# ScalarE schedule of the expert-score (`u`) stage: order of bank emptying and weight splitting, and placement of the gate exponential

A Trainium2 kernel in raw Bass, reviewed for correctness before it was run.

## The reference

~~~python
import math
import jax, jax.numpy as jnp
from jax import lax
import numpy as np
D_MODEL = 1024
BATCH = 1
SEQ = 256
DEPTH = 2
CHUNK = 64
N_MIXERS = 2
N_CONV_LAYERS = (DEPTH + 1) // 2
N_MLA_LAYERS = DEPTH // 2
CONV_WIDTH = 31
MLA_HEADS = 8
MLA_NOPE = 128
MLA_ROPE = 64
MLA_V = 128
MLA_Q_RANK = 384
MLA_KV_RANK = 256
ROPE_THETA = 10000.0
Q_BLOCK = 128
PEER_HEADS = 8
PEER_N_KEYS = 128
PEER_N_EXPERTS = PEER_N_KEYS * PEER_N_KEYS
PEER_D_QUERY = 256
PEER_TOPK = 16
PEER_TOKEN_BLOCK = 128
LN_EPS = 1e-5
RMS_EPS = 1e-6
DEEPNORM_ALPHA = (2 * DEPTH) ** 0.25
DEEPNORM_BETA = (8 * DEPTH) ** -0.25
kernel_name = 'hybrid_conv_mla_peer_deepnorm'
def layer_norm(x, g, b):
    xf = x.astype(jnp.float32)
    mu = jnp.mean(xf, axis=-1, keepdims=True)
    var = jnp.mean(jnp.square(xf - mu), axis=-1, keepdims=True)
    y = (xf - mu) * lax.rsqrt(var + LN_EPS)
    return (y * g.astype(jnp.float32) + b.astype(jnp.float32)).astype(x.dtype)
def rms_norm(x, g):
    xf = x.astype(jnp.float32)
    y = xf * lax.rsqrt(jnp.mean(jnp.square(xf), axis=-1, keepdims=True) + RMS_EPS)
    return (y * g.astype(jnp.float32)).astype(x.dtype)
def rope_tables(positions):
    inv = 1.0 / (ROPE_THETA ** (jnp.arange(0, MLA_ROPE, 2, dtype=jnp.float32) / MLA_ROPE))
    ang = positions.astype(jnp.float32)[..., None] * inv
    return jnp.cos(ang), jnp.sin(ang)
def rotary(t, cos, sin):
    half = t.shape[-1] // 2
    t1, t2 = t[..., :half], t[..., half:]
    cos = cos.astype(t.dtype)
    sin = sin.astype(t.dtype)
    return jnp.concatenate([t1 * cos - t2 * sin, t2 * cos + t1 * sin], axis=-1)
def conv_module(x, w_in, b_in, w_dw, b_dw, ln_g, ln_b, w_out, b_out):
    h = x @ w_in + b_in
    a, gate = jnp.split(h, 2, axis=-1)
    h = a * jax.nn.sigmoid(gate)
    h = lax.conv_general_dilated(
        h, w_dw[:, None, :], window_strides=(1,), padding=[(CONV_WIDTH - 1, 0)],
        dimension_numbers=('NWC', 'WIO', 'NWC'), feature_group_count=D_MODEL) + b_dw
    h = jax.nn.silu(layer_norm(h, ln_g, ln_b))
    return h @ w_out + b_out
def mla_mixer(x, cos, sin, w_in, q_norm, kv_norm, w_uq, w_uk, w_uv, w_out):
    B, S, _ = x.shape
    c = x @ w_in
    c_q = rms_norm(c[..., :MLA_Q_RANK], q_norm)
    c_kv = rms_norm(c[..., MLA_Q_RANK:MLA_Q_RANK + MLA_KV_RANK], kv_norm)
    k_rope = rotary(c[..., MLA_Q_RANK + MLA_KV_RANK:], cos, sin)
    q = (c_q @ w_uq).reshape(B, S, MLA_HEADS, MLA_NOPE + MLA_ROPE)
    q_nope = q[..., :MLA_NOPE]
    q_rope = rotary(q[..., MLA_NOPE:], cos[:, :, None, :], sin[:, :, None, :])
    k_nope = (c_kv @ w_uk).reshape(B, S, MLA_HEADS, MLA_NOPE)
    v = (c_kv @ w_uv).reshape(B, S, MLA_HEADS, MLA_V)
    scale = (MLA_NOPE + MLA_ROPE) ** -0.5
    nb = S // Q_BLOCK
    key_chunk = jnp.arange(S) // CHUNK
    def to_blocks(t):
        return t.reshape(B, nb, Q_BLOCK, *t.shape[2:]).swapaxes(0, 1)
    def attend(args):
        qn, qr, start = args
        s = (jnp.einsum('bqhd,bkhd->bhqk', qn, k_nope)
             + jnp.einsum('bqhr,bkr->bhqk', qr, k_rope)).astype(jnp.float32) * scale
        q_chunk = (start + jnp.arange(Q_BLOCK)) // CHUNK
        mask = key_chunk[None, :] <= q_chunk[:, None]
        s = jnp.where(mask, s, jnp.finfo(jnp.float32).min)
        p = jax.nn.softmax(s, axis=-1).astype(v.dtype)
        return jnp.einsum('bhqk,bkhd->bqhd', p, v)
    starts = jnp.arange(nb, dtype=jnp.int32) * Q_BLOCK
    o = lax.map(attend, (to_blocks(q_nope), to_blocks(q_rope), starts))
    o = o.swapaxes(0, 1).reshape(B, S, MLA_HEADS * MLA_V)
    return o @ w_out
def peer(x, w_q, sub_keys, u, v):
    B, S, D = x.shape
    T = B * S
    xt = x.reshape(T, D)
    q = (xt @ w_q).reshape(T, PEER_HEADS, 2, PEER_D_QUERY // 2)
    s = jnp.einsum('thpd,pnd->thpn', q, sub_keys).astype(jnp.float32)
    sv, si = lax.top_k(s, PEER_TOPK)
    cand = sv[:, :, 0, :, None] + sv[:, :, 1, None, :]
    cv, ci = lax.top_k(cand.reshape(T, PEER_HEADS, PEER_TOPK * PEER_TOPK), PEER_TOPK)
    i1 = jnp.take_along_axis(si[:, :, 0, :], ci // PEER_TOPK, axis=-1)
    i2 = jnp.take_along_axis(si[:, :, 1, :], ci % PEER_TOPK, axis=-1)
    experts = (i1 * PEER_N_KEYS + i2).reshape(T, PEER_HEADS * PEER_TOPK)
    gates = jax.nn.softmax(cv, axis=-1).reshape(T, PEER_HEADS * PEER_TOPK).astype(x.dtype)
    nb = T // PEER_TOKEN_BLOCK
    def expert_block(args):
        xb, eb, gb = args
        ub = jnp.take(u, eb, axis=0)
        a = jax.nn.gelu(jnp.einsum('td,tkd->tk', xb, ub), approximate=False) * gb
        vb = jnp.take(v, eb, axis=0)
        return jnp.einsum('tk,tkd->td', a, vb)
    y = lax.map(expert_block, (xt.reshape(nb, PEER_TOKEN_BLOCK, D),
                               experts.reshape(nb, PEER_TOKEN_BLOCK, -1),
                               gates.reshape(nb, PEER_TOKEN_BLOCK, -1)))
    return y.reshape(B, S, D)
def setup_inputs(seed: int = 0) -> dict:
    key = jax.random.key(seed)
    ks = jax.random.split(key, 32)
    f32 = jnp.float32
    D, L, Lc, Lm = D_MODEL, DEPTH, N_CONV_LAYERS, N_MLA_LAYERS
    nrm = lambda k, shape, s: jax.random.normal(k, shape, f32) * s
    gain = lambda k, shape: 1.0 + 0.02 * jax.random.normal(k, shape, f32)
    x = jax.random.normal(ks[0], (BATCH, SEQ, D), f32)
    offsets = jax.random.randint(ks[1], (BATCH, 1), 0, 4096, dtype=jnp.int32)
    positions = offsets + jnp.arange(SEQ, dtype=jnp.int32)[None, :]
    return {
        'x': x,
        'positions': positions,
        'conv_w_in': nrm(ks[2], (Lc, D, 2 * D), D ** -0.5),
        'conv_b_in': nrm(ks[3], (Lc, 2 * D), 0.02),
        'conv_w_dw': nrm(ks[4], (Lc, CONV_WIDTH, D), CONV_WIDTH ** -0.5),
        'conv_b_dw': nrm(ks[5], (Lc, D), 0.02),
        'conv_ln_g': gain(ks[6], (Lc, D)),
        'conv_ln_b': nrm(ks[7], (Lc, D), 0.02),
        'conv_w_out': nrm(ks[8], (Lc, D, D), D ** -0.5 * DEEPNORM_BETA),
        'conv_b_out': nrm(ks[9], (Lc, D), 0.02),
        'mla_w_in': nrm(ks[10], (Lm, D, MLA_Q_RANK + MLA_KV_RANK + MLA_ROPE), D ** -0.5),
        'mla_q_norm': gain(ks[11], (Lm, MLA_Q_RANK)),
        'mla_kv_norm': gain(ks[12], (Lm, MLA_KV_RANK)),
        'mla_w_uq': nrm(ks[13], (Lm, MLA_Q_RANK, MLA_HEADS * (MLA_NOPE + MLA_ROPE)), MLA_Q_RANK ** -0.5),
        'mla_w_uk': nrm(ks[14], (Lm, MLA_KV_RANK, MLA_HEADS * MLA_NOPE), MLA_KV_RANK ** -0.5),
        'mla_w_uv': nrm(ks[15], (Lm, MLA_KV_RANK, MLA_HEADS * MLA_V), MLA_KV_RANK ** -0.5 * DEEPNORM_BETA),
        'mla_w_out': nrm(ks[16], (Lm, MLA_HEADS * MLA_V, D), (MLA_HEADS * MLA_V) ** -0.5 * DEEPNORM_BETA),
        'peer_w_q': nrm(ks[17], (L, D, PEER_HEADS * PEER_D_QUERY), D ** -0.5),
        'peer_sub_keys': nrm(ks[18], (L, 2, PEER_N_KEYS, PEER_D_QUERY // 2), (PEER_D_QUERY // 2) ** -0.5),
        'peer_u': nrm(ks[19], (L, PEER_N_EXPERTS, D), D ** -0.5),
        'peer_v': nrm(ks[20], (L, PEER_N_EXPERTS, D), DEEPNORM_BETA),
        'ln1_g': gain(ks[21], (L, D)),
        'ln1_b': nrm(ks[22], (L, D), 0.02),
        'ln2_g': gain(ks[23], (L, D)),
        'ln2_b': nrm(ks[24], (L, D), 0.02),
    }
def reference(x, positions, conv_w_in, conv_b_in, conv_w_dw, conv_b_dw, conv_ln_g, conv_ln_b,
              conv_w_out, conv_b_out, mla_w_in, mla_q_norm, mla_kv_norm, mla_w_uq, mla_w_uk,
              mla_w_uv, mla_w_out, peer_w_q, peer_sub_keys, peer_u, peer_v,
              ln1_g, ln1_b, ln2_g, ln2_b):
    cos, sin = rope_tables(positions)
    for i in range(DEPTH):
        j = i // N_MIXERS
        if i % N_MIXERS == 0:
            mix = conv_module(x, conv_w_in[j], conv_b_in[j], conv_w_dw[j], conv_b_dw[j],
                              conv_ln_g[j], conv_ln_b[j], conv_w_out[j], conv_b_out[j])
        else:
            mix = mla_mixer(x, cos, sin, mla_w_in[j], mla_q_norm[j], mla_kv_norm[j],
                            mla_w_uq[j], mla_w_uk[j], mla_w_uv[j], mla_w_out[j])
        x = layer_norm(DEEPNORM_ALPHA * x + mix, ln1_g[i], ln1_b[i])
        ff = peer(x, peer_w_q[i], peer_sub_keys[i], peer_u[i], peer_v[i])
        x = layer_norm(DEEPNORM_ALPHA * x + ff, ln2_g[i], ln2_b[i])
    return x
_drawn_inputs = setup_inputs
def setup_inputs(seed=0):
    import zlib
    import numpy as np
    out = dict(_drawn_inputs(seed))
    spreads = {}
    factors = {'mla_q_norm': 8.0, 'mla_kv_norm': 8.0}
    for name, (base, spread) in spreads.items():
        noise = np.random.default_rng([zlib.crc32(name.encode()), seed]).standard_normal(out[name].shape)
        drawn = base * np.exp(spread * noise) if base else spread * noise
        out[name] = __import__('jax').numpy.asarray(drawn.astype(out[name].dtype))
    for name, factor in factors.items():
        out[name] = (out[name] * factor).astype(out[name].dtype)
    return out
~~~

## The kernel before

This version passed the check below.

Parts that the change does not touch are left out, as marked.

~~~python
from contextlib import ExitStack
import concourse.bass as bass
from concourse import mybir
F32 = mybir.dt.float32
F32R = mybir.dt.float32r
F16 = mybir.dt.float16
I32 = mybir.dt.int32
U32 = mybir.dt.uint32
ACT = mybir.ActivationFunctionType
ALU = mybir.AluOpType
AX = mybir.AxisListType
P = 128
D = 1024
T = 256
HALVES = T // P
KD = D // P
DEPTH = 2
ALPHA = float((2 * DEPTH) ** 0.25)
LN_EPS = 1e-5
RMS_EPS = 1e-6
TAPS = 31
PAD = TAPS - 1
ROW = PAD + T + 2
HEADS = 8
NOPE, ROPE = 128, 64
Q_RANK, KV_RANK = 384, 256
KQ, KKV = Q_RANK // P, KV_RANK // P
CHUNK = 64
SCALE = float((NOPE + ROPE) ** -0.5)
MASKED = -1e30
PH = 8
NKEYS = 128
TOPK = 16
HP = 2 * PH
LOWEST = -3.0e38
RING = 3
SPLIT = 80
BATCH = 8
BATCHES = T // BATCH
ROUNDS = BATCHES // 2
WIDTHS = [(0, SPLIT), (SPLIT, NKEYS)]
GATE_SCALE = 2.0 ** 15
assert RING * ROUNDS == NKEYS - SPLIT
STREAM = [("conv_in", 2 * KD), ("conv_out", KD), ("wq0", HP), ("u0", NKEYS), ("v0", NKEYS),
          ("mla_in", KQ + KKV + 2), ("mla_out", KD), ("wq1", HP), ("u1", NKEYS), ("v1", NKEYS)]
FIRST, BLOCKS = {}, {}
_g = 0
for _name, _n in STREAM:
    FIRST[_name], BLOCKS[_name] = _g, _n
    _g += _n
TOTAL = _g
LOW_BY = []
_cuts = [(0, "pool"), (FIRST["conv_out"] + RING, "vector")]
for _l in range(DEPTH):
    _cuts += [(FIRST[f"wq{_l}"], "pool"), (FIRST[f"wq{_l}"] + RING, "vector")]
    _cuts += [(FIRST[f"u{_l}"] + RING, "pool"), (FIRST[f"v{_l}"] + RING * (ROUNDS + 1), "vector")]
    if _l == 0:
        _cuts += [(FIRST["mla_in"], "pool")]
_made = {"pool": 0, "vector": 0}
for _i, (_a, _who) in enumerate(_cuts):
    _b = _cuts[_i + 1][0] if _i + 1 < len(_cuts) else TOTAL
    LOW_BY.append((_a, _b, _who, _made[_who]))
    _made[_who] += _b - _a
PROJECTED = {"conv_in": 0, "wq0": 2 * KD, "u0": 2 * KD + HP, "mla_in": 2 * KD + HP + NKEYS}
PROJECTED["wq1"] = PROJECTED["mla_in"] + BLOCKS["mla_in"]
PROJECTED["u1"] = PROJECTED["wq1"] + HP
PARTS = 2
PART = KD // PARTS
SPLITS_BEFORE = [PARTS + KD + HALVES * PARTS * _n for _n in range(2 * DEPTH - 1)]
C_BIN, C_BDW, C_LNG, C_LNB, C_TAPS = 0, 2 * KD, 3 * KD, 4 * KD, 5 * KD
CONV_COLS = 5 * KD + KD * TAPS
M_QN, M_KVN, M_FREQ = 0, KQ, KQ + KKV
MLA_COLS = KQ + KKV + 1
LN_ROWS = [3, 2, 2, 2]
def low_parts(a, b):
    for lo, hi, who, made in LOW_BY:
        if max(a, lo) < min(b, hi):
            yield max(a, lo), min(b, hi), who, made - lo
def in_threes(eng, a, b, body):
    rounds = (b - a) // RING
    if rounds >= 2:
        with eng.Fori(0, rounds) as i:
            for r in range(RING):
                body(i, a + r)
        a += RING * rounds
    for g in range(a, b):
        body(0, g)
def in_rounds(eng, a, rounds, body):
    for r in range(RING):
        body(0, 0, a + r, r)
    with eng.Fori(0, rounds - 2) as i:
        for r in range(RING):
            body(i, 1, a + RING + r, r)
    for r in range(RING):
        body(0, rounds - 1, a + RING * (rounds - 1) + r, r)
def program(nc, x_rows, x_cols, positions, conv_par, mla_par, ln_par, keys, w_uq, w_uk, w_uv,
            blocks, out):
    with ExitStack() as ctx:
        def sb(name, shape, dtype=F32):
            return ctx.enter_context(nc.sbuf_tensor(name, shape, dtype))
        def sem(name):
            return ctx.enter_context(nc.semaphore(name))
        big = sb("big", [P, NKEYS, T])
        raw = sb("raw", [P, RING, D])
        high = sb("high", [P, RING, D], F32R)
        low = sb("low", [P, RING, D], F32R)
        xT_high = sb("xT_high", [P, KD, T], F32R)
        xT_low = sb("xT_low", [P, KD, T], F32R)
        x = sb("x", [P, HALVES, D])
        aux = sb("aux", [P, 3 * D])
        iota = sb("iota", [P, P])
        ident = sb("ident", [P, P])
        ones = sb("ones", [P, P])
        chosenT = sb("chosenT", [P, 4, T], F16)
        iota_b = sb("iota_b", [P, P * BATCH], F16)
        onehot2 = sb("onehot2", [P, P * BATCH], F16)
        warm = sb("warm", [P, 1])
        stats = sb("stats", [P, 64])
        work = ctx.enter_context(nc.psum_tensor("work", [P, 4, 512], F32))
        y = ctx.enter_context(nc.psum_tensor("y", [P, 4, 512], F32))
        def room(slot, width, dtype=None):
            flat = big[:].rearrange("p b t -> p (b t)")[:, slot * T:slot * T + width]
            return flat if dtype is None else flat.bitcast(dtype)
        xT_in = room(0, KD * T).rearrange("p (k t) -> p k t", k=KD)
        conv_p = room(8, CONV_COLS)
        value = room(44, KD * T).rearrange("p (k t) -> p k t", k=KD)
        value_gate = room(52, KD * T).rearrange("p (k t) -> p k t", k=KD)
        padded = room(14, KD * ROW).rearrange("p (k t) -> p k t", k=KD)
        conv = room(24, KD * T).rearrange("p (k t) -> p k t", k=KD)
        squares = room(32, KD * T).rearrange("p (k t) -> p k t", k=KD)
        mean_c, var_c, std_c, rstd_c = (room(40 + n, T) for n in range(4))
        keysT = room(73, 2 * NKEYS).rearrange("p (s n) -> p s n", s=2)
        queryT = room(112, HP * T).rearrange("p (j t) -> p j t", j=HP)
        scores = room(96, HALVES * HP * NKEYS).rearrange("p (j n) -> p j n", n=NKEYS)
        top_v = room(80, HALVES * HP * TOPK)
        top_i = room(82, HALVES * HP * TOPK)
        cand_v = room(84, HALVES * PH * TOPK)
        cand_i = room(85, HALVES * PH * TOPK, U32)
        rank1_u, rank2_u = room(86, T, U32), room(87, T, U32)
        rank1, rank2 = room(88, T), room(89, T)
        sel_v = [room(90, TOPK), room(90, 2 * TOPK)[:, TOPK:]]
        sel_i = [room(91, TOPK, U32), room(91, 2 * TOPK, U32)[:, TOPK:]]
        row_a, row_b = [room(92, T), room(86, T)], [room(93, T), room(87, T)]
# ... lines 144 to 175 left out
        low_made = {"pool": sem("low_made_by_pool"), "vector": sem("low_made_by_vector")}
        block_used = sem("block_used")
        emptied = sem("emptied")
        xT_in_ok = [sem(f"xT_input_in_{part}") for part in range(PARTS)]
# ... lines 180 to 208 left out
        score_ok = sem("scores_copied")
        expo_in = sem("gates_centred")
        expo_ok = sem("gates_exponentiated")
        chosen_ok = sem("experts_chosen")
        chosen_mm = sem("chosen_transposed")
        chosenT_ok = sem("chosen_copied")
# ... lines 215 to 240 left out
        waits_taken = sem("waits_taken")
        def g_of(i, c):
            return i * RING + c
        def wait_apart(eng, semaphore, value):
# ... lines 245 to 261 left out
        def _(sp):
# ... lines 263 to 278 left out
            for name, _ in STREAM:
                a = max(FIRST[name], RING)
                for lo, hi, who, offset in low_parts(a - RING, end_of[name] - RING):
                    def one(i, c):
                        wait_apart(sp, high_made, g_of(i, c - RING + 1))
                        wait_apart(sp, low_made[who], g_of(i, c - RING + 1 + offset))
                        load(name, i, c)
                    in_threes(sp, lo + RING, hi + RING, one)
            for h in range(HALVES):
                sp.wait_ge(x_ready, 2 * (2 * DEPTH - 1) + h + 1)
                sp.dma_start(out[h], x[:, h, :]).then_inc(out_ok, 16)
            sp.wait_ge(out_ok, 16 * HALVES)
        def make_low(eng, ops, who, i, c):
            slot = c % RING
            eng.wait_ge(high_made, g_of(i, c + 1))
            ops.tensor_tensor(low[:, slot, :], raw[:, slot, :], high[:, slot, :].bitcast(F32),
                              ALU.subtract).then_inc(low_made[who], 1)
        @block.gpsimd
        def _(pool):
            def low_stage(a, b):
                in_threes(pool, a, b, lambda i, c: make_low(pool, nc.gpsimd, "pool", i, c))
            nc.gpsimd.iota(iota[:], [[1, P]], base=0, channel_multiplier=0,
                           allow_small_or_imprecise_dtypes=True).then_inc(consts, 1)
# ... lines 302 to 320 left out
        def _(pe):
            def wait_low(who, offset, i, c):
                pe.wait_ge(low_made[who], g_of(i, c + 1 + offset))
            def project_block(name, who, offset, i, c, splits=None):
                first = FIRST[name]
                wait_low(who, offset, i, c)
                if not (c < first + RING):
                    pe.wait_ge(emptied, g_of(i, c - RING + 1 - first + PROJECTED[name]))
                s = c % RING
                for k in range(KD):
# ... lines 331 to 333 left out
                    for n, (w, m) in enumerate(((high, xT_high), (high, xT_low), (low, xT_high))):
                        mm = nc.tensor.matmul(work[:, s, 0:T], w[:, s, cols], m[:, k, :],
                                              start=(k == 0 and n == 0),
                                              stop=(k == KD - 1 and n == 2))
                mm.then_inc(block_used, 1)
            def project(name, blocks=None, splits=None, skip=0):
                first = FIRST[name]
                for lo, hi, who, offset in low_parts(first + skip, first + (blocks or BLOCKS[name])):
                    def one(i, c):
                        project_block(name, who, offset, i, c)
                    head = min(hi, first + RING)
                    for g in range(lo, head):
                        project_block(name, who, offset, 0, g, splits if g == first else None)
                    in_threes(pe, max(lo, head), hi, one)
            def combine_block(a_slot, s, start, stop, halves=range(HALVES)):
                for h in halves:
# ... lines 350 to 355 left out
                if HALVES - 1 in halves:
                    mm.then_inc(block_used, 1)
                return mm
            def combine_last(a_slots, g0):
# ... lines 360 to 405 left out
            for layer in range(DEPTH):
# ... lines 407 to 493 left out
                for h in range(HALVES):
                    for j in range(HP):
# ... lines 496 to 500 left out
                        if j % 4 == 3:
                            mm.then_inc(score_mm, 1)
                project(f"u{layer}", SPLIT)
                pe.wait_ge(chosen_ok, layer + 1)
                for q in range(3):
                    for h in range(HALVES):
# ... lines 507 to 510 left out
                def spread(phase, i, n, q):
# ... lines 512 to 517 left out
                    per_bank = BATCH // banks.shape[1]
                    one = token_parts(onehots[:, q, 0, 0:(hi - lo) * BATCH])
                    for t in range(BATCH):
                        for part in range(2):
                            mm = nc.tensor.matmul(banks[:, t // per_bank, t % per_bank, :],
                                                  token_parts(onehots[:, q, 1 + part, :])[:, t, :],
                                                  one[:, t, :], start=(part == 0), stop=(part == 1))
                    mm.then_inc(spread_ok, 1)
                (_, _, who, offset), = low_parts(FIRST[f"u{layer}"] + SPLIT, end_of[f"u{layer}"])
                def project_round(i, n, c, r):
                    project_block(f"u{layer}", who, offset, i, c)
                    if r == RING - 1:
                        spread(0, i, n, 0)
                        spread(0, i, n, 1)
                in_rounds(pe, FIRST[f"u{layer}"] + SPLIT, ROUNDS, project_round)
                pe.wait_ge(emptied, PROJECTED[f"u{layer}"] + NKEYS)
                pe.wait_ge(gated, batches_before(layer, 1))
                v = f"v{layer}"
                first = FIRST[v]
                def gathered(start, stop, who, offset, i, c):
                    wait_low(who, offset, i, c)
                    pe.wait_ge(a_low, g_of(i, c + 1 - first + NKEYS * layer))
                    combine_block(c % RING, c % RING, start, stop)
                phase_1 = first + RING * ROUNDS
# ... lines 542 to 549 left out
                for lo, hi, who, offset in low_parts(phase_1, end_of[v]):
                    in_threes(pe, lo, min(hi, last), lambda i, c: gathered(False, False, who, offset, i, c))
                wait_low(who, offset, 0, end_of[v] - 1)
                pe.wait_ge(a_low, NKEYS * (layer + 1))
                combine_last([g % RING for g in range(last, last + RING)], last)
                if layer + 1 < DEPTH:
                    turn_x(2 * layer + 1)
        @block.scalar
        def _(act):
            A = nc.scalar.activation
            def make_high(i, c):
                slot = c % RING
                act.wait_ge(landed[slot], i * 16 + 16 * (c // RING + 1))
                if c >= RING:
                    act.wait_ge(block_used, g_of(i, c - RING + 1))
                A(high[:, slot, :], raw[:, slot, :], ACT.Copy).then_inc(high_made, 1)
            def project(name, empty, first=0):
                g0 = FIRST[name]
                def one(i, c):
                    act.wait_ge(block_used, g_of(i, c + 1))
                    make_high(i, c + RING)
                    empty(i, c - g0, c % RING)
                in_threes(act, g0 + first, end_of[name], one)
            def ln_rows(n):
                for r in range(LN_ROWS[n]):
                    act.dma_start(aux[:, r * D:(r + 1) * D],
                                  ln_par[n, r:r + 1, :].to_broadcast([P, D])).then_inc(ln_in[n], 16)
            def std(n, next_blocks=()):
                A(warm[:], ones[:, 0:1], ACT.Sqrt)
                for h in range(HALVES):
                    if h > 0:
                        for g in next_blocks:
                            make_high(0, g)
                    act.wait_ge(var_ok, HALVES * n + h + 1)
                    A(stats[:, 30 + h:31 + h], stats[:, 28 + h:29 + h], ACT.Sqrt).then_inc(std_ok, 1)
# ... lines 585 to 589 left out
                          work[:, 2 * h + part, :].rearrange("p (k t) -> p k t", t=P),
                          ACT.Copy).then_inc(xT_hi_ok, 1)
            act.wait_ge(xT_in_ok[0], 16)
            for part in range(PARTS):
                if part > 0:
                    make_high(0, 0)
                    act.wait_ge(xT_in_ok[part], 16)
                ks = slice(PART * part, PART * (part + 1))
                A(xT_high[:, ks, :], xT_in[:, ks, :], ACT.Copy).then_inc(xT_hi_ok, 1)
            for g in range(1, RING):
                make_high(0, g)
            act.wait_ge(conv_par_in, 16)
            for t in range(2 * KD):
                if t == RING:
                    for h in range(HALVES):
                        act.dma_start(x[:, h, :], x_rows[h]).then_inc(x_in, 16)
                    ln_rows(0)
                    act.dma_start(keysT, keys[0]).then_inc(keys_in, 16)
                act.wait_ge(block_used, t + 1)
                chunk, gate = t // 2, t % 2
                bias = conv_p[:, C_BIN + gate * KD + chunk:C_BIN + gate * KD + chunk + 1]
                dst = value_gate if gate else value
                A(dst[:, chunk, :], work[:, t % RING, 0:T], ACT.Sigmoid if gate else ACT.Identity,
                  bias=bias).then_inc(emptied, 1)
                make_high(0, t + RING)
            for k in range(KD):
                act.wait_ge(mean_ok, k + 1)
                A(squares[:, k, :], conv[:, k, :], ACT.Square).then_inc(sq_ok, 1)
            act.wait_ge(cvar_ok, 1)
            A(std_c, var_c, ACT.Sqrt).then_inc(cstd_ok, 1)
            for k in range(KD + 1):
                if k < KD:
                    act.wait_ge(norm_ok, k + 1)
                    A(squares[:, k, :], conv[:, k, :], ACT.Silu,
                      bias=conv_p[:, C_LNB + k:C_LNB + k + 1],
                      scale=conv_p[:, C_LNG + k:C_LNG + k + 1]).then_inc(silu_ok, 1)
                if k > 0:
                    act.wait_ge(silu_ok, k)
                    A(xT_high[:, k - 1, :], squares[:, k - 1, :], ACT.Copy).then_inc(xT_hi_ok, 1)
            in_threes(act, FIRST["conv_out"], end_of["conv_out"] - RING,
                      lambda i, c: make_high(i, c + RING))
            for layer in range(DEPTH):
                if layer == 1:
                    act.wait_ge(block_used, end_of["v0"])
                    for dst, src in ((mla_p, mla_par), (uq_w, w_uq), (uk_w, w_uk), (uv_w, w_uv)):
                        act.dma_start(dst, src).then_inc(mla_in, 16)
                    act.dma_start(keysT, keys[1]).then_inc(keys_in, 16)
                    act.dma_start(pos_i, positions.to_broadcast([P, T])).then_inc(mla_in, 16)
                    act.wait_ge(x_ready, HALVES * 2)
                    ln_rows(2)
                    split_xT(1)
                    def empty(i, t, bank):
                        dst = latent[:, t, :] if t < KQ + KKV else k_rot[:, t - KQ - KKV, :]
                        A(dst, work[:, bank, 0:T], ACT.Copy).then_inc(emptied, 1)
                    g0 = FIRST["mla_in"]
                    for t in range(BLOCKS["mla_in"]):
                        if t == BLOCKS["mla_in"] - 1:
                            A(warm[:], ones[:, 0:1], ACT.Sqrt)
                            act.wait_ge(rms_var, 1)
                            A(rms[:], rms[:], ACT.Sqrt).then_inc(rms_std, 1)
                        act.wait_ge(block_used, g0 + t + 1)
                        empty(0, t, (g0 + t) % RING)
                        if t == KQ + KKV - 1:
                            act.wait_ge(emptied, PROJECTED["mla_in"] + t + 1)
                            A(lat_sq[:], latent[:], ACT.Square).then_inc(lat_sq_ok, 1)
                        make_high(0, g0 + t + RING)
                    act.wait_ge(ang_ok, 1)
                    A(sinT, angle, ACT.Sin)
                    A(cosT, turns, ACT.Sin).then_inc(trig_ok, 1)
                    for j in range(12 + HEADS):
                        act.wait_ge(small_mm, j + 1)
                        dst = queries[:, j, :] if j < 12 else keys_n[:, j - 12, :]
                        A(dst, work[:, j % 4, 0:T], ACT.Copy).then_inc(small_ok, 1)
                    def exps(h):
                        act.wait_ge(att_m, h + 1)
                        for q in range(HALVES):
                            cols = slice(q * P, q * P + (q + 1) * P)
                            n = 4 * (h % 2) + q
                            mm = A(probs[:, h % 2, cols], probs[:, h % 2, cols], ACT.Exp,
                                   bias=att_st[:, n:n + 1], scale=SCALE,
                                   accum_out=att_st[:, 8 + n:9 + n])
                        mm.then_inc(att_e, 1)
                    def emptyo(h):
                        act.wait_ge(att_o, h + 1)
                        A(xT_high[:, h, :], work[:, 3, 0:T],
                          ACT.Copy).then_inc(att_h, 1)
                    exps(0)
                    for h in range(HEADS):
                        if h + 1 < HEADS:
                            exps(h + 1)
                        emptyo(h)
                        if 1 <= h and h - 1 + RING < KD:
                            make_high(0, FIRST["mla_out"] + h - 1 + RING)
                std(2 * layer, range(FIRST[f"wq{layer}"], FIRST[f"wq{layer}"] + RING))
                split_xT(2 * layer)
                project(f"wq{layer}", lambda i, t, bank: A(
                    queryT[:, bass.ds(i * RING + t, 1), :].rearrange("p o t -> p (o t)"),
                    work[:, bank, 0:T], ACT.Copy).then_inc(emptied, 1))
                for n in range(HALVES * HP // 4):
                    act.wait_ge(score_mm, 8 * layer + n + 1)
                    A(scores[:, 4 * n:4 * n + 4, :].rearrange("p j n -> p (j n)"), y[:, n % 4, :],
                      ACT.Copy).then_inc(score_ok, 1)
                def gelu(i, t, bank):
                    A(big[:, bass.ds(i * RING + t, 1), :].rearrange("p o t -> p (o t)"),
                      work[:, bank, 0:T], ACT.Gelu).then_inc(emptied, 1)
                u0 = FIRST[f"u{layer}"]
                for part in range(2):
                    a, b = ((u0, u0 + SPLIT), (u0 + SPLIT, u0 + NKEYS))[part]
                    def one(i, c):
                        act.wait_ge(block_used, g_of(i, c + 1))
                        make_high(i, c + RING)
                        gelu(i, c - u0, c % RING)
                    in_threes(act, a, b, one)
                    if part == 0:
                        act.wait_ge(expo_in, layer + 1)
                        A(cand_v, cand_v, ACT.Exp).then_inc(expo_ok, 1)
                        act.wait_ge(chosen_ok, layer + 1)
                v0 = FIRST[f"v{layer}"]
                act.wait_ge(gated, batches_before(layer, 1))
                def a_hi(i, c):
                    A(xT_high[:, c % RING, :],
                      big[:, bass.ds(i * RING + (c - v0), 1), :].rearrange("p o t -> p (o t)"),
                      ACT.Copy).then_inc(a_high, 1)
                for g in range(v0, v0 + RING):
                    a_hi(0, g)
                def one_v(i, c):
                    act.wait_ge(block_used, g_of(i, c + 1))
                    a_hi(i, c + RING)
                    make_high(i, c + RING)
                in_threes(act, v0, v0 + SPLIT - RING, one_v)
                act.wait_ge(gated, batches_before(layer, 2))
                ln_rows(2 * layer + 1)
                in_threes(act, v0 + SPLIT - RING, v0 + NKEYS - RING, one_v)
                std(2 * layer + 1, range(FIRST["mla_in"], FIRST["mla_in"] + RING)
                    if layer + 1 < DEPTH else ())
        @block.vector
        def _(dve):
            V = nc.vector
            count = [0]
            def step(ins):
                count[0] += 1
                ins.then_inc(v_step, 1)
                dve.wait_ge(v_step, count[0])
            def step_before(ins):
                count[0] += 1
                ins.then_inc(v_step, 1)
                if count[0] > 1:
                    dve.wait_ge(v_step, count[0] - 1)
            def low_stage(a, b):
                in_threes(dve, a, b, lambda i, c: make_low(dve, V, "vector", i, c))
            def layer_norm(n, end, bias_in=False):
                dve.wait_ge(ln_in[n], 16 * LN_ROWS[n])
                for h in range(HALVES):
                    xs = x[:, h, :]
                    if h == 0:
                        dve.wait_ge(y_half, n + 1)
                    else:
                        dve.wait_ge(block_used, end)
                    ys = y[:, 2 * h:2 * h + 2, :].rearrange("p b n -> p (b n)")
                    if bias_in:
                        step(V.tensor_tensor(xs, xs, ys, ALU.add))
                    else:
                        step(V.scalar_tensor_tensor(xs, xs, ALPHA, ys, ALU.mult, ALU.add))
                    V.bn_stats(stats[:, 12 * h:12 * h + 6], xs[:, 0:512])
                    step(V.bn_stats(stats[:, 12 * h + 6:12 * h + 12], xs[:, 512:1024]))
                    step(V.bn_aggr(stats[:, 24 + 2 * h:26 + 2 * h], stats[:, 12 * h:12 * h + 12]))
                    V.tensor_scalar(stats[:, 28 + h:29 + h], stats[:, 25 + 2 * h:26 + 2 * h], LN_EPS,
                                    None, ALU.add).then_inc(var_ok, 1)
                    step(V.scalar_tensor_tensor(xs, xs, stats[:, 24 + 2 * h:25 + 2 * h], aux[:, 0:D],
                                                ALU.subtract, ALU.mult))
                    dve.wait_ge(std_ok, HALVES * n + h + 1)
                    step(V.reciprocal(stats[:, 32 + h:33 + h], stats[:, 30 + h:31 + h]))
                    V.scalar_tensor_tensor(xs, xs, stats[:, 32 + h:33 + h], aux[:, D:2 * D],
                                           ALU.mult, ALU.add).then_inc(x_ready, 1)
            def split_xT(n):
                for h in range(HALVES):
                    for part in range(PARTS):
                        dve.wait_ge(xT_hi_ok, SPLITS_BEFORE[n] + PARTS * h + part + 1)
                        at = (slice(None), slice(PART * part, PART * (part + 1)), slice(h * P, (h + 1) * P))
                        V.tensor_tensor(xT_low[at],
                                        work[:, 2 * h + part, :].rearrange("p (k t) -> p k t", t=P),
                                        xT_high[at].bitcast(F32), ALU.subtract).then_inc(xT_lo_ok, 1)
            def select(layer):
                dve.wait_ge(score_ok, 8 * (layer + 1))
                steps = 7
                before = layer * steps * HALVES * (HP + PH)
                def top16(i, before, width, fill, values, indices):
                    def did(ins, k, lane):
                        ins.then_inc(v_loop, 1)
                        n = 2 * k + lane
                        if n > 0:
                            wait_apart(dve, v_loop, i * (2 * steps) + (before + n))
                    for k in range(steps):
                        for lane in range(2):
                            ra, rb = row_a[lane][:, 0:width], row_b[lane][:, 0:width]
                            sv, si = sel_v[lane], sel_i[lane]
                            at = bass.ds(i * 2 * TOPK + lane * TOPK, TOPK)
                            if k == 0:
                                did(fill(ra, i, lane), k, lane)
                            elif k == 1:
                                did(V.max(sv[:, 0:8], ra), k, lane)
                            elif k == 2:
                                V.max_index(si[:, 0:8], sv[:, 0:8], ra)
                                did(V.match_replace(rb, sv[:, 0:8], ra, LOWEST), k, lane)
                            elif k == 3:
                                did(V.max(sv[:, 8:16], rb), k, lane)
                            elif k == 4:
                                did(V.max_index(si[:, 8:16], sv[:, 8:16], rb), k, lane)
                            elif k == 5:
                                did(V.tensor_copy(values[:, at], sv), k, lane)
                            else:
                                did(V.tensor_copy(indices[:, at], si), k, lane)
                def side_scores(ra, i, lane):
                    return V.tensor_copy(
                        ra, scores[:, bass.ds(i * 2 + lane, 1), :].rearrange("p o n -> p (o n)"))
                def sums(ra, i, lane):
                    at = i * 4 * TOPK + lane * 2 * TOPK
                    return V.tensor_tensor(ra.rearrange("p (a b) -> p a b", b=TOPK),
                                           top_v[:, bass.ds(at, TOPK)].unsqueeze(2)
                                           .to_broadcast([P, TOPK, TOPK]),
                                           top_v[:, bass.ds(at + TOPK, TOPK)].unsqueeze(1)
                                           .to_broadcast([P, TOPK, TOPK]), ALU.add)
                with dve.Fori(0, HALVES * HP // 2) as i:
                    top16(i, before, NKEYS, side_scores, top_v, top_i)
                before += steps * HALVES * HP
                dve.wait_ge(v_loop, before)
                with dve.Fori(0, HALVES * PH // 2) as i:
                    top16(i, before, TOPK * TOPK, sums, cand_v, cand_i)
                before += steps * HALVES * PH
                dve.wait_ge(v_loop, before)
                cv = cand_v.rearrange("p (j k) -> p j k", k=TOPK)
                shape = [P, HALVES * PH, TOPK]
                step(V.tensor_copy(gate_inv, cv[:, :, 0]))
                V.tensor_tensor(cv, cv, gate_inv.unsqueeze(2).to_broadcast(shape),
                                ALU.subtract).then_inc(expo_in, 1)
                V.tensor_scalar(rank1_u, cand_i, 4, None, ALU.logical_shift_right)
                step(V.tensor_scalar(rank2_u, cand_i, TOPK - 1, None, ALU.bitwise_and))
# ... lines 827 to 831 left out
                for h in range(HALVES):
                    for side, rank in ((0, rank1), (1, rank2)):
# ... lines 834 to 842 left out
                        step(V.tensor_reduce(chosen[:, side, h * P:(h + 1) * P],
                                             picked.rearrange("p (k i) -> p k i", i=TOPK),
                                             AX.X, ALU.add))
                dve.wait_ge(expo_ok, layer + 1)
                step(V.tensor_reduce(gate_sum, cv, AX.X, ALU.add))
                step(V.reciprocal(gate_inv, gate_sum))
                V.tensor_tensor(chosen[:, 2, :].rearrange("p (j k) -> p j k", k=TOPK), cv,
                                gate_inv.unsqueeze(2).to_broadcast(shape),
                                ALU.mult).then_inc(chosen_ok, 1)
            def make_onehots(layer, phase, i, b):
                lo, hi = WIDTHS[phase]
# ... lines 854 to 863 left out
                if before > 0:
                    dve.wait_ge(hots_ok, i * 2 + before)
                equal(onehot2[:], 1, 0, NKEYS).then_inc(hot2_ok, 1)
                dve.wait_ge(hot2_ok, i * 2 + (before + 1))
                for part in range(2):
                    last = V.tensor_tensor(
                        onehots[:, b % 2, 1 + part, :].rearrange("p (i t) -> p i t", t=BATCH),
                        onehot2[:].rearrange("p (i t) -> p i t", t=BATCH),
                        of_tokens(2 + part, NKEYS), ALU.mult)
                last.then_inc(hots_ok, 1)
            def gate(layer, phase, i, b):
# ... lines 875 to 886 left out
            def gate_low_blocks(layer):
# ... lines 888 to 893 left out
                for b in range(2):
                    make_onehots(layer, 0, 0, b)
                dve.wait_ge(emptied, PROJECTED[f"u{layer}"] + SPLIT)
                gate_round(layer, 0, 0, 0)
                with dve.Fori(0, ROUNDS - 2) as i:
                    gate_round(layer, 0, i, 1)
                gate_round(layer, 0, 0, ROUNDS - 1)
            def gate_and_combine(layer):
                v0 = FIRST[f"v{layer}"]
                def a_lo(i, c):
                    dve.wait_ge(a_high, g_of(i, c - v0 + NKEYS * layer + 1))
                    V.tensor_tensor(xT_low[:, c % RING, :],
                                    big[:, bass.ds(i * RING + (c - v0), 1), :].rearrange("p o t -> p (o t)"),
# ... lines 907 to 910 left out
                for b in range(2):
                    make_onehots(layer, 1, 0, b)
                dve.wait_ge(emptied, PROJECTED[f"u{layer}"] + NKEYS)
                def round_(i, n, c, r):
                    a_lo(i, c)
                    if r == RING - 1:
                        gate_round(layer, 1, i, n)
                in_rounds(dve, v0 + RING, ROUNDS, round_)
                def one(i, c):
                    a_lo(i, c)
                    make_low(dve, V, "vector", i, c)
                in_threes(dve, v0 + RING * (ROUNDS + 1), end_of[f"v{layer}"], one)
            for part in range(PARTS):
                ks = slice(PART * part, PART * (part + 1))
# ... lines 925 to 1088 left out
TWO_PI_PARTS = _two_pi_parts()
def kernel(x, positions, conv_w_in, conv_b_in, conv_w_dw, conv_b_dw, conv_ln_g, conv_ln_b,
# ... lines 1091 to 1118 left out
    mla_in = stationary(np.concatenate(
        [w[:, :r0], np.tile(w[:, r0:r0 + half], 4), np.tile(w[:, r0 + half:r0 + ROPE], 4)], axis=1))
# ... lines 1121 to 1129 left out
    mla_par = np.concatenate([per_channel(arr["mla_q_norm"][0]), per_channel(arr["mla_kv_norm"][0]),
                              np.tile(freq, 4)[:, None]], axis=1)
    ln_par = np.stack([np.stack([arr["ln1_g"][0], arr["ln1_b"][0], arr["conv_b_out"][0]]),
                       np.stack([arr["ln2_g"][0], arr["ln2_b"][0], arr["ln2_b"][0]]),
                       np.stack([arr["ln1_g"][1], arr["ln1_b"][1], arr["ln1_b"][1]]),
                       np.stack([arr["ln2_g"][1], arr["ln2_b"][1], arr["ln2_b"][1]])])
    experts = NKEYS * NKEYS
    ins = {
        "x_rows": xr.reshape(HALVES, P, D),
# ... lines 1139 to 1156 left out
    aps = {k: nc.dram_tensor(k, v.shape, mybir.dt.from_np(v.dtype), kind="ExternalInput").ap()
           for k, v in ins.items()}
    out = nc.dram_tensor("out", (HALVES, P, D), F32, kind="ExternalOutput").ap()
# ... lines 1160 to 1165 left out
~~~

## The change

In the `u` stage of each PEER layer, the loop is rewritten so that its body starts with the Gelu; as before, ScalarE empties a projected block with Gelu before it waits for the next block and splits a further weight block. The gate exponential moves from after block 79 to after block 65 (`EXP_AT = 66`), so VectorE can finish the gates while low blocks are still being projected. Blocks 80 and up still wait for `chosen_ok`, because their Gelu outputs overwrite the selection scratch in `big`.

~~~diff
--- before.py
+++ after.py
@@ -34,8 +34,9 @@
 HP = 2 * PH
 LOWEST = -3.0e38
 RING = 3
 SPLIT = 80
+EXP_AT = 66
 BATCH = 8
 BATCHES = T // BATCH
 ROUNDS = BATCHES // 2
 WIDTHS = [(0, SPLIT), (SPLIT, NKEYS)]
@@ -691,20 +692,25 @@
                       ACT.Copy).then_inc(score_ok, 1)
                 def gelu(i, t, bank):
                     A(big[:, bass.ds(i * RING + t, 1), :].rearrange("p o t -> p (o t)"),
                       work[:, bank, 0:T], ACT.Gelu).then_inc(emptied, 1)
+                def split_after(i, c):
+                    act.wait_ge(block_used, g_of(i, c + 1))
+                    make_high(i, c + RING)
+                def one(i, c):
+                    gelu(i, c - u0, c % RING)
+                    split_after(i, c + 1)
                 u0 = FIRST[f"u{layer}"]
-                for part in range(2):
-                    a, b = ((u0, u0 + SPLIT), (u0 + SPLIT, u0 + NKEYS))[part]
-                    def one(i, c):
-                        act.wait_ge(block_used, g_of(i, c + 1))
-                        make_high(i, c + RING)
-                        gelu(i, c - u0, c % RING)
-                    in_threes(act, a, b, one)
-                    if part == 0:
-                        act.wait_ge(expo_in, layer + 1)
-                        A(cand_v, cand_v, ACT.Exp).then_inc(expo_ok, 1)
-                        act.wait_ge(chosen_ok, layer + 1)
+                split_after(0, u0)
+                in_threes(act, u0, u0 + EXP_AT, one)
+                act.wait_ge(expo_in, layer + 1)
+                A(cand_v, cand_v, ACT.Exp).then_inc(expo_ok, 1)
+                in_threes(act, u0 + EXP_AT, u0 + SPLIT - 1, one)
+                gelu(0, SPLIT - 1, (u0 + SPLIT - 1) % RING)
+                act.wait_ge(chosen_ok, layer + 1)
+                split_after(0, u0 + SPLIT)
+                in_threes(act, u0 + SPLIT, u0 + NKEYS - 1, one)
+                gelu(0, NKEYS - 1, (u0 + NKEYS - 1) % RING)
                 v0 = FIRST[f"v{layer}"]
                 act.wait_ge(gated, batches_before(layer, 1))
                 def a_hi(i, c):
                     A(xT_high[:, c % RING, :],
~~~

## The check

The check is the build for the chip, then a run in the instruction-level simulator with its race detector on. The run must end, and the outputs must be finite and agree with the reference within bounds. The ways it can end:

A. it passes
B. a data race: two accesses to the same memory (SBUF, PSUM or DRAM) that nothing orders, a PSUM bank conflict among them
C. a semaphore race: a wait that different increments can meet, or an increment or clear that is not ordered with a wait and can change what the wait sees
D. deadlock or hang: instructions wait on each other for ever, whether the build finds the cycle, the simulator stops, or the run times out
E. NaN or inf turns up in an output or on the way
F. wrong values: finite, but they differ from the reference by more than the check allows
G. a read of memory that was never written or still holds another tile's data, or an access out of bounds
H. the build refuses the kernel: no space, an operand or instruction that the hardware rules do not allow, or a check of the builder such as low-precision accumulation
I. the chip stops the program with an error

## The review, before the run

**Set of blocks.** The old loop ran `make_high(c + RING)` and `gelu(c)` for c = u0..u0+127.
- The new code calls `split_after` at u0, at u0+1..u0+66 (first loop), at u0+67..u0+79 (second), at u0+80, and at u0+81..u0+127 (third). That makes highs u0+3..u0+130, each once, as before.
- Gelu runs on 0..65, 66..78, 79, 80..126 and 127, which is 128 `emptied` increments. `PROJECTED` and VectorE's wait `PROJECTED[...] + SPLIT` still count correctly.

**Loop arithmetic.** `in_threes` gets spans of 66 (22 rounds), 13 (4 rounds and 1) and 47 (15 rounds and 2). Inside a loop, `c % RING` is static and i adds multiples of three. `split_after(i, c + 1)` therefore keeps the right slot, and `i * 16 + 16 * (c // RING + 1)` the right `landed` count. `u0` is assigned after `one` is defined but before it is called.

**Gelu before its wait.** `gelu(c)` carries no wait of its own. `block_used >= c + 1` was taken in the preceding `split_after` for c, on the same in-order engine. This also holds across a loop's back edge and at the peeled blocks u0, u0+80 and the two final Gelus.

**Deadlock around the ring.** After `gelu(c)`, ScalarE waits for block c+1. TensorE needs `emptied` only up to block c-2 for it, and high c+1 already exists. The low halves from u0+3 on belong to `pool`, so VectorE inside `select` does not hold them up.

**Deadlock at the exponential.** At the `expo_in` wait, highs reach u0+69 and Gelus reach 65. TensorE can run through block 68 and then stalls. VectorE needs only `score_ok`, already given, to raise `expo_in`. ScalarE then gives `expo_ok` and goes on.

At block 80, highs reach u0+82 and all 80 low Gelus are done before `chosen_ok` is awaited. TensorE can therefore finish `project(f"u{layer}", SPLIT)` and pass its own `chosen_ok` wait.

**Ordering that the move removes.** This deserves the least trust. Formerly `expo_ok`, and hence `chosen_ok`, implied that Gelu 79 had finished. Now they imply only Gelu 65.

Gelus 66..79 can now overlap VectorE's gate sums and the `chosen` write, and Gelus 77..79 also TensorE's transposes of `chosen` and the first one-hots. Those Gelus touch only `big` slots 66..79 and `work` banks 0..2.
- Slot 73 holds `keysT`. The score matmuls read it before any u block, so `block_used` orders that reuse.
- `cand_v` is slot 84, and the other visible selection rooms are 80 and above. Scratch below 80 would already have collided with Gelu in the old version.
- VectorE reads low blocks only after `emptied` reaches SPLIT.
- Block u0+80 takes its own `emptied` wait, for 78 Gelus, so it does not rely on the old implication.
- The transposes' destination is not shown. Three results of 256 fp32 columns do not fit one 512-column bank. In the visible code, block u0+80 follows with no wait on `chosenT_ok`, so banks 0..2 of `work` would not have been a sound destination even before. `y` is free at that time, since the scores were copied before `select`. A destination in `y` shares no bank with Gelu.

**Exp buffer.** `A(cand_v, cand_v, ACT.Exp)` still follows `expo_in`, and VectorE reads the result only after `expo_ok`. No new VectorE operation can overlap it.

**High Gelu blocks.** Slots 80 and up are written after `chosen_ok` and after block u0+80 is used. TensorE finishes reading `chosen` before that block, so the scratch is dead.

**Hand-over to v.** `split_after` at u0+127 waits for all u blocks before `a_hi` overwrites `xT_high`, as before. High v0+2 is made before the last Gelu, and its slot's previous block has been used.

**Numerics, shapes and build.** The functions, operands and dtypes are the same. The waits per loop body are the same in number.

Chances: A 93%, B 3%, C 1%, D 1%, E 0.3%, F 1%, G 0.3%, H 0.3%, I 0.1%.

Forecast: A

## The result

The version passed the check.

## An earlier try

An earlier version of this change deadlocked:

~~~text
DeadlockException: Deadlock detected!
simulate(): machine quiescent with 30 timeline(s) still parked — deadlock:
  core 0 I-1860: parked on DeviceAcquire { device: Engine { engine: PE, component: WAIT_STAGE }, role: OTHER, parts: DeviceParts { mask: 65535, mode: 0 } }
  core 0 I-1860: parked on SemWait { wait: SyncWait { sync_type: semaphore, id: 145, ant_name: Some("experts_chosen"), wait_mode: sem_ge_imm, wait_value: Some(1), wait_reg: None }, receive_overhead_ns: 29 }
  core 0 I-1861: parked on DeviceAcquire { device: Engine { engine: PE, component: WAIT_STAGE }, role: OTHER, parts: DeviceParts { mask: 65535, mode: 0 } }
  core 0 I-1862: parked on DeviceAcquire { device: Engine { engine: PE, component: WAIT_STAGE }, role: OTHER, parts: DeviceParts { mask: 65535, mode: 0 } }
  core 0 I-1863: parked on DeviceAcquire { device: Engine { engine: PE, component: WAIT_STAGE }, role: OTHER, parts: DeviceParts { mask: 65535, mode: 0 } }
  core 0 I-1864: parked on DeviceAcquire { device: Engine { engine: PE, component: WAIT_STAGE }, role: OTHER, parts: DeviceParts { mask: 65535, mode: 0 } }
[cut]
~~~

From that version to this one:

~~~diff
--- before.py
+++ after.py
@@ -29,18 +29,19 @@
 SCALE = float((NOPE + ROPE) ** -0.5)
 MASKED = -1e30
 PH = 8
 NKEYS = 128
 TOPK = 16
 HP = 2 * PH
 LOWEST = -3.0e38
 RING = 3
 SPLIT = 80
+EXP_AT = 66
 BATCH = 8
 BATCHES = T // BATCH
 ROUNDS = BATCHES // 2
 WIDTHS = [(0, SPLIT), (SPLIT, NKEYS)]
 GATE_SCALE = 2.0 ** 15
 assert RING * ROUNDS == NKEYS - SPLIT
 STREAM = [("conv_in", 2 * KD), ("conv_out", KD), ("wq0", HP), ("u0", NKEYS), ("v0", NKEYS),
           ("mla_in", KQ + KKV + 2), ("mla_out", KD), ("wq1", HP), ("u1", NKEYS), ("v1", NKEYS)]
 FIRST, BLOCKS = {}, {}
@@ -686,32 +687,34 @@
                     queryT[:, bass.ds(i * RING + t, 1), :].rearrange("p o t -> p (o t)"),
                     work[:, bank, 0:T], ACT.Copy).then_inc(emptied, 1))
                 for n in range(HALVES * HP // 4):
                     act.wait_ge(score_mm, 8 * layer + n + 1)
                     A(scores[:, 4 * n:4 * n + 4, :].rearrange("p j n -> p (j n)"), y[:, n % 4, :],
                       ACT.Copy).then_inc(score_ok, 1)
                 def gelu(i, t, bank):
                     A(big[:, bass.ds(i * RING + t, 1), :].rearrange("p o t -> p (o t)"),
                       work[:, bank, 0:T], ACT.Gelu).then_inc(emptied, 1)
-                u0 = FIRST[f"u{layer}"]
                 def split_after(i, c):
                     act.wait_ge(block_used, g_of(i, c + 1))
                     make_high(i, c + RING)
                 def one(i, c):
                     gelu(i, c - u0, c % RING)
                     split_after(i, c + 1)
+                u0 = FIRST[f"u{layer}"]
                 split_after(0, u0)
-                for part in range(2):
-                    in_threes(act, *((u0, u0 + SPLIT), (u0 + SPLIT, u0 + NKEYS - 1))[part], one)
-                    if part == 0:
-                        act.wait_ge(expo_in, layer + 1)
-                        A(cand_v, cand_v, ACT.Exp).then_inc(expo_ok, 1)
-                        act.wait_ge(chosen_ok, layer + 1)
+                in_threes(act, u0, u0 + EXP_AT, one)
+                act.wait_ge(expo_in, layer + 1)
+                A(cand_v, cand_v, ACT.Exp).then_inc(expo_ok, 1)
+                in_threes(act, u0 + EXP_AT, u0 + SPLIT - 1, one)
+                gelu(0, SPLIT - 1, (u0 + SPLIT - 1) % RING)
+                act.wait_ge(chosen_ok, layer + 1)
+                split_after(0, u0 + SPLIT)
+                in_threes(act, u0 + SPLIT, u0 + NKEYS - 1, one)
                 gelu(0, NKEYS - 1, (u0 + NKEYS - 1) % RING)
                 v0 = FIRST[f"v{layer}"]
                 act.wait_ge(gated, batches_before(layer, 1))
                 def a_hi(i, c):
                     A(xT_high[:, c % RING, :],
                       big[:, bass.ds(i * RING + (c - v0), 1), :].rearrange("p o t -> p (o t)"),
                       ACT.Copy).then_inc(a_high, 1)
                 for g in range(v0, v0 + RING):
                     a_hi(0, g)
~~~

## Which parts matter

Each of these was run through the same check:

- the change without its part at lines 695 to 706 (from `u0 = FIRST[f"u{layer}"]`) of the kernel before: passed the check

## Why

**The cycle that the earlier try had.** Its ScalarE loop ran `one` over u0..u0+79 and reached the exponential only afterwards. The loop's last call to `one` is for block u0+79. It ends in `split_after(i, c + 1)`, which waits for `block_used` to reach u0+81, so for block u0+80.

In code order, three waits then closed:
- ScalarE sat in that wait, ahead of `A(cand_v, cand_v, ACT.Exp).then_inc(expo_ok, 1)`.
- VectorE sat at `dve.wait_ge(expo_ok, layer + 1)`, ahead of the instruction that raises `chosen_ok`.
- TensorE sat at `pe.wait_ge(chosen_ok, layer + 1)`, which stands between `project(f"u{layer}", SPLIT)` and block u0+80.

The tool shows TensorE's end: `ant_name: Some("experts_chosen")` with `wait_value: Some(1)`, which is layer 0. The lines for ScalarE and VectorE are cut, so those two ends come from the code.

**Why this version has no cycle.** The first loop ends after u0+65, and its last `split_after` waits for block u0+66. Exp follows. No `block_used` wait ahead of Exp on ScalarE names a block past u0+66 (the `landed` waits, for loads, reach u0+69), and TensorE needs no `chosen_ok` of this layer for blocks below u0+80.

At Exp, 66 low blocks have been emptied and highs exist through u0+69. Block u0+68 needs `emptied` of 66 past its base, so TensorE can supply every block that ScalarE has waited for by then.

Gelu 79 is peeled, and `split_after(0, u0 + SPLIT)` comes after both Exp and `chosen_ok`. By the code either difference alone opens the cycle: an earlier Exp, or a later wait for block u0+80. Neither was run alone. Setting `EXP_AT` to 80 would bring the wait for u0+80 back ahead of Exp (not run).

**Gelu without its own wait.** `gelu(i, c - u0, c % RING)` reads a `work` bank. The wait for that block stands in the preceding `split_after` on the same engine, and each loop starts from one already done. Without the opening `split_after(0, u0)`, Gelu 0 would read bank `u0 % RING` with nothing ordering it after the projection (not run).

**Bank reuse and counts.** From block u0+3 on, TensorE's projection in this stage refills a bank only after the `emptied` wait in `project_block`. The spans 66, 13 and 47, with the two peeled Gelus, make 128 increments. The two opening splits and the three loops make highs u0+3 to u0+130, each once. A missed Gelu would leave the `emptied` waits on `PROJECTED[f"u{layer}"] + NKEYS` short (not run).

**Ordering given up.** `chosen_ok` now implies Gelu 65, no longer Gelu 79. VectorE's gating does not lean on that: it has `dve.wait_ge(emptied, PROJECTED[f"u{layer}"] + SPLIT)`. `cand_v` is slot 84, outside the Gelu range 66..79. Gelu 80 still follows `act.wait_ge(chosen_ok, layer + 1)`, which VectorE raises at the end of its selection, and the wait for block u0+80, which TensorE projects after its transposes of `chosen`. By the visible code the slots from 80 up are then no longer needed as selection scratch.

**What is not settled.** The run with lines 695 to 706 kept in their old form passed. That leaves the new helper definitions and `EXP_AT` unused and restores the old schedule, so it says little about the new one. The destination of the `chosen` transposes is in lines left out. That nothing there collides with Gelus 66..79 rests on the passing run with the race detector on.

## On a chip

The check gives no time, so whether the new order is faster on a chip is open. The Trainium skill's page "ScalarE: Activation LUTs" puts a switch to a different table set at about 2.7 µs and lists gelu and exp as anchors of different sets; by the code Exp stood between Gelus before and still does, so the move by itself removes no such switch.

## The review in hindsight

The review was right. What decided it was "Deadlock at the exponential": it counted how far highs, Gelus and TensorE's blocks stand when ScalarE reaches `expo_in`, and found that TensorE could run through block 68 and that VectorE needs only `score_ok` to raise `expo_in`. The cycle of the earlier try ran through this same exponential.

It also asked which ordering the move of Exp gave up. It answered that with the slot numbers, the `emptied` waits of VectorE and of block u0+80, and an inference that the transposes write to `y`.

One real gap: the review never said why `split_after(0, u0 + SPLIT)` and the peeled Gelu 79 exist. Under "At block 80" it notes that the low Gelus precede `chosen_ok`, but it does not say that a wait for block u0+80 ahead of Exp would close a cycle through `expo_ok` and `chosen_ok`. Naming that limit would have shown what the new loop shape requires: Exp must stay ahead of the wait for block u0+80. The review put least trust in the lost ordering; the earlier try, a different version, failed at the seam at block 80.

## What to carry to other kernels

When a loop body is turned so that it waits for the next item at its end, its last trip waits for the first item past the loop. Check whether the producer holds that item behind something the waiting engine supplies only after the loop. If so, peel the last trip and put its wait after what the engine supplies, or move what the producer is waiting for ahead of that wait. When a signal is moved earlier, list what it used to imply and, for each point that something still relies on, find another wait or check that the accesses share no memory or PSUM bank.
